# A change to a kernel

A Trainium2 kernel in Tile. Each change is traced through the code before it is run; then its result is given, and at the end why.

## The inputs

From the reference program:

~~~python
D_MODEL = 1024
BATCH = 1
SEQ = 1024
DEPTH = 2
MEM_LEN = 256
CHUNK = 64
NORM_EPS = 1e-6
GLA_HEADS = 4
GLA_DK = 64
GLA_DV = 96
GLA_RANK = 16
GLA_GATE_NORMALIZER = 16.0
GDN_HEADS = 4
GDN_DK = 96
GDN_DV = 96
GDN_CONV = 5
XA_HEADS = 4
XA_DH = 64
GLA_W = GLA_HEADS * GLA_DV
GDN_W = GDN_HEADS * GDN_DV
XA_W = XA_HEADS * XA_DH
MIX_W = GLA_W + GDN_W + XA_W
GDN_QKV_W = 2 * GDN_HEADS * GDN_DK + GDN_W
IN_SIZES = (
    GLA_HEADS * GLA_DK,
    GLA_HEADS * GLA_DK,
    GLA_W,
    GLA_W,
    2 * GLA_RANK,
    GDN_QKV_W,
    GDN_W,
    2 * GDN_HEADS,
    2 * GDN_HEADS,
    XA_W,
    XA_W,
)
IN_W = sum(IN_SIZES)
kernel_name = "hymba_gla_gdn_memxattn_encoder"
_drawn_inputs = setup_inputs
def setup_inputs(seed: int = 0) -> dict:
    key = jax.random.key(seed)
    ks = jax.random.split(key, 20)
    f32 = jnp.float32
    x = jax.random.normal(ks[0], (BATCH, SEQ, D_MODEL), f32)
    mem = jax.random.normal(ks[1], (BATCH, MEM_LEN, D_MODEL), f32)
    norm_w = 1.0 + 0.02 * jax.random.normal(ks[2], (DEPTH, D_MODEL), f32)
    w_in = jax.random.normal(ks[3], (DEPTH, D_MODEL, IN_W), f32) * D_MODEL ** -0.5
    gla_w2 = jax.random.normal(ks[4], (DEPTH, 2, GLA_RANK, GLA_HEADS * GLA_DK), f32) * GLA_RANK ** -0.5
    gla_b = 0.1 * jax.random.normal(ks[5], (DEPTH, 2, GLA_HEADS * GLA_DK), f32)
    gla_norm_w = 1.0 + 0.02 * jax.random.normal(ks[6], (DEPTH, GLA_DV), f32)
    gdn_conv_w = jax.random.normal(ks[7], (DEPTH, GDN_QKV_W, GDN_CONV), f32) * GDN_CONV ** -0.5
    gdn_a_log = jnp.log(jax.random.uniform(ks[8], (DEPTH, 2, GDN_HEADS), f32, 1.0, 16.0))
    dt = jnp.exp(jax.random.uniform(ks[9], (DEPTH, 2, GDN_HEADS), f32,
                                    math.log(1e-3), math.log(1e-1)))
    gdn_dt_bias = dt + jnp.log(-jnp.expm1(-dt))
    gdn_norm_w = 1.0 + 0.02 * jax.random.normal(ks[10], (DEPTH, GDN_DV), f32)
    mem_norm_w = 1.0 + 0.02 * jax.random.normal(ks[11], (DEPTH, D_MODEL), f32)
    xa_w_kv = jax.random.normal(ks[12], (DEPTH, D_MODEL, 2 * XA_W), f32) * D_MODEL ** -0.5
    xa_norm_w = 1.0 + 0.02 * jax.random.normal(ks[13], (DEPTH, XA_DH), f32)
    w_out = jax.random.normal(ks[14], (DEPTH, MIX_W, D_MODEL), f32) * MIX_W ** -0.5
    final_norm_w = 1.0 + 0.02 * jax.random.normal(ks[15], (D_MODEL,), f32)
    return {"x": x, "mem": mem, "norm_w": norm_w, "w_in": w_in, "gla_w2": gla_w2, "gla_b": gla_b,
            "gla_norm_w": gla_norm_w, "gdn_conv_w": gdn_conv_w, "gdn_a_log": gdn_a_log,
            "gdn_dt_bias": gdn_dt_bias, "gdn_norm_w": gdn_norm_w, "mem_norm_w": mem_norm_w,
            "xa_w_kv": xa_w_kv, "xa_norm_w": xa_norm_w, "w_out": w_out, "final_norm_w": final_norm_w}
def setup_inputs(seed=0):
    import zlib
    import numpy as np
    out = dict(_drawn_inputs(seed))
    spreads = {}
    factors = {'gla_b': 2.705,
     'gla_norm_w': 5.671,
     'gdn_norm_w': 6.135,
     'mem_norm_w': 5.153,
     'xa_norm_w': 7.341,
     'final_norm_w': 2.86}
    for name, (base, spread) in spreads.items():
        noise = np.random.default_rng([zlib.crc32(name.encode()), seed]).standard_normal(out[name].shape)
        drawn = base * np.exp(spread * noise) if base else spread * noise
        out[name] = __import__('jax').numpy.asarray(drawn.astype(out[name].dtype))
    for name, factor in factors.items():
        out[name] = (out[name] * factor).astype(out[name].dtype)
    return out
~~~

## The kernel

This version passes the check below. Parts that the changes do not touch are left out, as marked.

~~~python
import math
import numpy as np
import concourse.bass as bass
import concourse.tile as tile
from concourse import mybir
from concourse.masks import make_identity
F32 = mybir.dt.float32
F32R = mybir.dt.float32r
I32 = mybir.dt.int32
BF16 = mybir.dt.bfloat16
AF = mybir.ActivationFunctionType
ALU = mybir.AluOpType
AX = mybir.AxisListType
MT = bass.MemoryType
P = 128
T = 1024
D = 1024
DEPTH = 2
NT = 8
KT = 8
HEADS = 4
HD = 96
GK = 64
MEM = 256
EPS = 1e-6
IN_W = 3376
C_GQ, C_GK, C_GV, C_GZ, C_LR = 0, 256, 512, 896, 1280
C_QKV, C_DZ, C_DB, C_DA, C_XQ, C_XZ = 1312, 2464, 2848, 2856, 2864, 3120
NEG = -30000.0
FILL = 2300
LAG = 2
PRE_D = 24
INV0 = 20000
INV = 6000
CUT = 30
MIX0 = 4
DEN0 = 3
ORD = (4, 3, 5, 2, 6, 1, 7, 0)
class Kern:
    def __init__(self, tc, a, out):
        self.tc = tc
        self.nc = tc.nc
        self.a = a
        self.out = out
        self.flip = 0
    def pool(self, name, bufs=1, side=None, space=None):
        kw = dict(name=name, bufs=bufs)
        if space is not None:
            kw["space"] = space
        if space is not MT.DRAM:
            kw["reuse_waits"] = "tile"
        if side is not None:
            kw["side"] = side
        cm = self.tc.tile_pool(**kw)
        p = cm.__enter__()
        p_close = lambda: cm.__exit__(None, None, None)
        return p, p_close
    def act(self, out, in_, func=AF.Copy, **kw):
        return self.nc.scalar.activation(out, in_, func, **kw)
    def tt(self, out, a, b, op):
        return self.nc.vector.tensor_tensor(out, a, b, op=op)
    def ptt(self, out, a, b, op):
        return self.nc.gpsimd.tensor_tensor(out, a, b, op=op)
    def pin(self, i):
        self.tc.keep_in_program_order(i)
        return i
    def mat(self, *args, **kw):
        return self.pin(self.nc.tensor.matmul(*args, **kw))
    def tpose(self, *args, **kw):
        return self.pin(self.nc.tensor.transpose(*args, **kw))
    def sigmoid(self, out, x):
        self.act(out, x, AF.Exp, scale=-1.0)
        self.act(out, out, AF.Ln, bias=self.epsb(1.0, out))
        self.act(out, out, AF.Exp, scale=-1.0)
    def evac(self, out, in_):
        self.flip ^= 1
        if self.flip:
            self.act(out, in_)
        else:
            self.nc.vector.tensor_copy(out, in_)
    def rstd(self, out, ss, n, eps=EPS, mul=1.0):
        m2 = 1.0 / (mul * mul)
        self.act(out, ss, AF.Ln, scale=m2 / n, bias=self.epsb(m2 * eps, out))
        self.act(out, out, AF.Exp, scale=-0.5)
    def epsb(self, v, like):
        n = like.shape[0]
        return self.consts[round(v, 12)][0:n, :]
    def setup(self):
        nc = self.nc
        nc.scalar.preload_act_table_set("natural_log_exp_and_others")
        self.C, c0 = self.pool("C", side="left")
        C = self.C
        self.ident = C.tile([P, P], F32, name="ident")
# ... lines 94 to 96 left out
        for v in (EPS, EPS * HD, 1.0):
            key = round(v, 12)
            if key not in self.consts:
                t = C.tile([P, 1], F32, name=f"cst{len(self.consts)}")
                nc.vector.memset(t, v)
                self.consts[key] = t
        self.gB = C.tile([P, P], F32, name="gB")
        self.egc = C.tile([P, NT, 8], F32, name="egc")
        self.ekend = C.tile([P, NT, 8], F32, name="ekend")
        self.dec = C.tile([P, 2, NT, 8], F32, name="dec")
        self.nalog = C.tile([P, 8], F32, name="nalog")
        self.dtb = C.tile([P, 8], F32, name="dtb")
        self.convw = C.tile([P, 9, 5], F32, name="convw")
        self.onw = C.tile([P, KT], F32, name="onw")
        self.M = [C.tile([P, 4, NT, 64], F32, name=f"M{d}") for d in range(2)]
        self.DR, c1 = self.pool("DR", space=MT.DRAM)
        self.PS, c2 = self.pool("PS", space=MT.PSUM)
        self.closers = [c2, c1, c0]
    def psum(self, **bufs):
        p, close = self.pool("PX", space=MT.PSUM)
        self.PX, self.bufs = p, bufs
        return close
    def ps(self, tag, shape):
        tag = self.alias.get(tag, tag)
        if tag == "mm":
            return self.mm(shape)
        return self.PX.tile(shape, F32, tag=tag, name=tag, bufs=self.bufs[tag])
    def mm(self, shape=(P, 512)):
        return self.PS.tile(list(shape), F32, tag="mm", name="mm", bufs=2)
    def tr(self, shape=(P, 4, 128)):
        return self.ps("tr", list(shape))
    def split_w(self, pool, src, shape, tag, bufs):
        hi = pool.tile(shape, F32R, tag=tag + "h", name=tag + "h", bufs=bufs)
        raw = pool.tile(shape, F32, tag=tag + "l", name=tag + "r", bufs=bufs + 1)
        lo = pool.tile(shape, F32R, tag=tag + "l", name=tag + "l", bufs=bufs + 1)
        self.nc.sync.dma_start(raw, src)
        self.act(hi, raw)
        self.ptt(lo, raw, hi.bitcast(F32), ALU.subtract)
        return hi, lo
    def mm3(self, out, ah, al, bh, bl, first, last):
        mm = self.mat
        mm(out, ah, bh, start=first, stop=False)
        mm(out, ah, bl, start=False, stop=False)
        mm(out, al, bh, start=False, stop=last)
    def layer(self, l, xin, xout):
        self.sa, self.sb = ("left", "right") if l % 2 == 0 else ("right", "left")
        self.phase_norm(l, xin)
        self.phase_proj(l)
        self.phase_mix(l, xin, xout)
    def norm_rows(self, x, w_bc, out, junk, ss):
        self.act(junk, x, AF.Square, accum_out=ss)
        self.rstd(ss, ss, x.shape[-1])
        self.nc.vector.scalar_tensor_tensor(out, x, ss[:, 0:1], w_bc, op0=ALU.mult, op1=ALU.mult)
    def phase_norm(self, l, xin):
        nc = self.nc
        a = self.a
        self.Hp, self.closeH = self.pool("H", side=self.sa)
        self.W, self.closeW = self.pool("W", side=self.sa)
        N0, closeN0 = self.pool("N0", side=self.sb)
        self.Hh, self.Hl = [[None, None] for _ in range(4)], [[None, None] for _ in range(4)]
        for h in range(2):
            for k in range(4):
                self.Hh[k][h] = self.Hp.tile([P, 2, 512], F32R, name=f"Hh{k}{h}")
                self.Hl[k][h] = self.Hp.tile([P, 2, 512], F32R, name=f"Hl{k}{h}")
        self.lr_d = self.DR.tile([32, T], F32, tag="lrd", name="lr_d")
        closePX = self.psum(tr=2)
        x0 = N0.tile([P, D], F32, name="x0")
        nw = N0.tile([P, D], F32, name="nw")
        junk = N0.tile([P, D], BF16, name="junk")
        xs = {}
        def load(t):
            xs[t] = x0 if t == ORD[0] else N0.tile([P, D], F32, tag="x", name="x", bufs=3)
            nc.sync.dma_start(xs[t], xin[t])
# ... lines 170 to 174 left out
        for k in range(4):
            hi = N0.tile([P, 2, 432], F32R, name=f"w0h{k}")
            raw = N0.tile([P, 2, 432], F32, tag=f"w0l{k + 1}", name=f"w0r{k}", bufs=1)
            ks = slice(2 * k, 2 * k + 2)
            nc.sync.dma_start(raw[:, :, 48:432], win[:, ks, C_GV:C_GV + 384])
            nc.sync.dma_start(raw[:, :, 0:32], win[:, ks, C_LR:C_LR + 32])
            nc.sync.dma_start(raw[:, :, 32:48], win[:, ks, C_DB:C_DB + 16])
            w0h.append(hi)
            w0r.append(raw)
        self.ba = N0.tile([P, NT, 16], F32, name="ba")
        nc.sync.dma_start(self.convw, a["gdn_conv_w"][l].rearrange("(f p) j -> p f j", p=P))
# ... lines 186 to 190 left out
        self.vg = self.DR.tile([NT, P, 384], F32, tag="vg", name="vg")
        lr_tok = N0.tile([P, NT, 32], F32, name="lr_tok")
        def rows(t):
# ... lines 194 to 196 left out
            ss = N0.tile([P, 1], F32, tag="ss", name="ss", bufs=2)
            self.norm_rows(x, nw, x, junk, ss)
            for g in range(2):
# ... lines 200 to 203 left out
                for j in range(2):
# ... lines 205 to 207 left out
                    self.tt(self.Hl[kp][half][:, :, cs], src,
                            self.Hh[kp][half][:, :, cs].bitcast(F32), ALU.subtract)
        def first(t):
            half, tt = t // 4, t % 4
            cs = slice(tt * 128, tt * 128 + 128)
            p0 = self.mm()
            for kp in range(4):
                for j in range(2):
                    self.mm3(p0[:, 0:432], self.Hh[kp][half][:, j, cs], self.Hl[kp][half][:, j, cs],
                             w0h[kp][:, j, :], w0l[kp][:, j, :], kp + j == 0, kp == 3 and j == 1)
            nc.vector.tensor_copy(self.ba[:, t, :], p0[:, 32:48])
            nc.vector.tensor_copy(lr_tok[:, t, :], p0[:, 0:32])
            v_sb = N0.tile([P, 384], F32, tag="v_sb", name="v_sb", bufs=2)
# ... lines 221 to 224 left out
        for k in range(4):
            self.act(w0h[k], w0r[k])
            lo = N0.tile([P, 2, 432], F32R, tag=f"w0l{k}", name=f"w0l{k}", bufs=1)
            self.tt(lo, w0r[k], w0h[k].bitcast(F32), ALU.subtract)
            w0l.append(lo)
        for t in range(NT):
            if t + 2 < NT:
# ... lines 232 to 238 left out
        for g in range(2):
# ... lines 240 to 242 left out
            lr = N0.tile([32, 4, P], F32, tag="lr", name="lr", bufs=2)
# ... lines 244 to 248 left out
    def gates_a(self, N0):
# ... lines 250 to 256 left out
        def sm(name):
            return N0.tile([P, NT, 8], F32, name=name)
        e = sm("g_e")
        self.act(e, b_, AF.Exp, scale=-1.0)
# ... lines 261 to 266 left out
        self.act(y, y, AF.Exp, scale=-1.0)
# ... lines 268 to 282 left out
    def gates_b(self, N0):
        nc = self.nc
        g, beta = self.g, self.beta
        def tri(name, base, cm, pat):
            t = N0.tile([P, P], F32, name=name)
            nc.gpsimd.memset(t, 0.0)
            for h in range(2):
                s = slice(h * 64, h * 64 + 64)
                nc.gpsimd.memset(t[s, s], 1.0)
                nc.gpsimd.affine_select(
                    out=t[s, s], in_=t[s, s], pattern=[[pat, 64]],
                    compare_op=ALU.is_ge, fill=0.0, base=base, channel_multiplier=cm)
            return t
# ... lines 296 to 300 left out
        for h in range(2):
            t = N0.tile([P, P], F32, name=f"half{h}")
# ... lines 303 to 320 left out
        rows = N0.tile([64, 2, P], F32, name="rows")
        self.act(rows[:, 0, :], pt[0:64, 0, :])
        self.act(rows[:, 1, :], pt[0:64, 0, :], AF.Exp)
        self.gcr_d = self.DR.tile([NT, 8, P], F32, tag="gcr", name="gcr_d")
        self.row_d = self.DR.tile([NT, 8, P], F32, tag="rowd", name="row_d")
        nc.sync.dma_start(self.gcr_d.rearrange("t i c -> (t i) c"), rows[:, 0, :])
        nc.sync.dma_start(self.row_d.rearrange("t i c -> (t i) c"), rows[:, 1, :])
    def start_dense(self, l):
        self.qg = self.DR.tile([2, P, T], F32, tag="qg", name="qg")
        self.kg = self.DR.tile([2, P, T], F32, tag="kg", name="kg")
        self.xq = self.DR.tile([2, P, T], F32, tag="xq", name="xq")
        self.zT = self.DR.tile([8, P, T], F32, tag="zT", name="zT")
# ... lines 333 to 342 left out
        self.dense = self.dense_gen(l, items)
        self.tiles = 0
# ... lines 345 to 347 left out
        split = lambda i: self.split_w(self.W, win[:, :, items[i][0]:items[i][0] + 128], [P, KT, 128], "w", 2)
# ... lines 349 to 367 left out
    def pull(self, ns):
        while ns > 0:
            c = next(self.dense, None)
            if c is None:
                return
            ns -= c
    def upto(self, tiles):
        while self.tiles < tiles:
            next(self.dense)
    def spill(self, dst, func=AF.Copy, scale=1.0):
        st = {}
        def sink(half, ps):
            if half == 0:
                st["s"] = self.W.tile([P, T], F32, tag="sp", name="sp", bufs=1)
            s = st["s"]
            sh = s[:, half * 512:half * 512 + 512]
            if func == AF.Silu:
                self.act(sh, ps)
                g = self.W.tile([P, 512], F32, tag="sg", name="sg", bufs=1)
# ... lines 387 to 393 left out
    def conv_sink(self, f):
        nc = self.nc
        st = {}
        def sink(half, ps):
            if half == 0:
                st["pad"] = pad = self.ST.tile([P, T + 4], F32, tag="pad", name="pad", bufs=2)
                st["acc"] = self.ST.tile([P, T], F32, tag="acc", name="acc", bufs=3)
# ... lines 401 to 413 left out
    def conv_t(self, f, dst):
        acc = self.conv_out.pop(f)
        for g in range(2):
            ps = self.tr()
            for j in range(4):
                t = g * 4 + j
                self.tpose(ps[:, j, :], acc[:, t * 128:t * 128 + 128], self.ident)
            self.evac(dst[:, g * 4:g * 4 + 4, :], ps)
    def l2norm(self, ST, tok, mul):
        for g in range(4):
            v = tok[:, g * 2:g * 2 + 2, :].rearrange("p t (h d) -> p (t h) d", h=4)
            sq = ST.tile([P, T], F32, tag="acc", name="sq", bufs=3)[:, 0:8 * HD].rearrange("p (t d) -> p t d", d=HD)
            ss = ST.tile([P, 8], F32, tag="ssq", name="ssq", bufs=2)
            self.act(sq, v, AF.Square)
            self.nc.vector.tensor_reduce(ss, sq, op=ALU.add, axis=AX.X)
            self.rstd(ss, ss, 1.0, mul=mul)
            self.tt(v, v, ss.unsqueeze(2).to_broadcast([P, 8, HD]), ALU.mult)
    def back_t(self, tok, h, dst):
        nc = self.nc
        for g in range(2):
            ps = self.tr()
            for j in range(4):
                self.tpose(ps[0:HD, j, :], tok[:, g * 4 + j, h * HD:h * HD + HD], self.ident)
            self.evac(dst[:, g * 512:g * 512 + 512].rearrange("p (a b) -> p a b", a=4), ps[0:HD])
    def phase_proj(self, l):
# ... lines 439 to 441 left out
        ST = self.ST
        KTp, closeKT = self.pool("KT", side=self.sb)
        closePX = self.psum(tr=2, cp=2, kv=2)
        N = self.decays(GC)
        self.kv_d = self.DR.tile([2, NT, P, 384], F32, tag="kvd", name="kv_d")
        self.qd_d = self.DR.tile([2, HD, 4, T], F32, tag="qdd", name="qd_d")
        kT = [KTp.tile([HD, T], F32, name=f"kT{h}") for h in range(4)]
        qT = KTp.tile([HD, 4, T], F32, name="qT")
        tok = lambda: ST.tile([P, NT, 384], F32, tag="tok", name="tok", bufs=1)
        def v_out(i):
            v = ST.tile([P, NT, P], F32, tag="v_t", name="v_t", bufs=1)
            self.conv_t(6 + i, v)
            nc.sync.dma_start(self.kv_d[1, :, :, i * 128:i * 128 + 128].rearrange("t p c -> p t c"), v)
        U = 1290
# ... lines 456 to 482 left out
        for h in range(4):
            self.back_t(q_tok, h, qT[:, h, :])
            for d in range(2):
                row = ST.tile([P, T], F32, tag="acc", name="row", bufs=3)[0:HD]
                nc.sync.dma_start(row.rearrange("p (t c) -> p t c", t=NT),
                                  self.row_d[:, d * 4 + h].unsqueeze(0).to_broadcast([HD, NT, P]))
                self.ptt(row, row, qT[:, h, :], ALU.mult)
                nc.sync.dma_start(self.qd_d[d, :, h], row)
            self.pull(U)
        for _ in self.phase_a(N, kT, qT, KTp):
            self.pull(U)
        closeKT()
        self.closeST()
        SX, self.closeSX = self.pool("SX", side=self.sb)
        for g in self.invert(l, N, SX):
            self.pull(g)
        closePX()
    def decays(self, GC):
        nc = self.nc
        cap = GC.tile([P, 2, 64], F32, name="cap")
# ... lines 503 to 509 left out
        N = GC.tile([P, 4, NT, 2, 64], F32, name="N")
        gsrc = self.gcr_d.rearrange("t (d h) (f c) -> h f (t d) c", d=2, f=2)
        for h in range(4):
# ... lines 513 to 518 left out
            bshape = [P, NT, 2, 64]
            self.ptt(r, r, gcs.unsqueeze(3).to_broadcast(bshape), ALU.subtract)
            self.tt(r, r, cap.unsqueeze(1).to_broadcast(bshape), ALU.min)
            self.act(r, r, AF.Exp)
            self.ptt(r, r, bts.unsqueeze(3).to_broadcast(bshape), ALU.mult)
        return N
    def phase_a(self, N, kT, qT, SA):
        nc = self.nc
        qkd = self.DR.tile([4, P, NT, 2, 64], F32, tag="qkd", name="qkd")
        self.qkd = qkd
        for h in range(4):
            qk = SA.tile([P, NT, 2, 64], F32, tag="qk", name="qk", bufs=2)
            for g in range(2):
# ... lines 532 to 541 left out
                e = N[:, h, ts]
                self.tt(qk[:, ts], ps[:, :, 1, :].unsqueeze(2).to_broadcast(sh), e, ALU.mult)
                self.tt(e, ps[:, :, 0, :].unsqueeze(2).to_broadcast(sh), e, ALU.mult)
                yield
            nc.sync.dma_start(qkd[h], qk)
    def invert(self, l, N, SX):
        nc = self.nc
        U = SX.tile([P, 2, 32, 32], F32, name="U")
        kv = self.mem_kv(l, SX)
        next(kv)
        Nv = N.rearrange("p h t d (e c) -> p d e (h t) c", e=2)
        turn = lambda v, d: v.rearrange("p s c -> p c s") if d == 0 else v
# ... lines 554 to 557 left out
        X = SX.tile([P, 2, 32, 32], F32, name="X")
# ... lines 559 to 562 left out
        X2 = SX.tile([P, 2, 32, n2], F32, name="X2")
# ... lines 564 to 566 left out
        for j in range(31, 0, -1):
            c0 = max(j - CUT, 0)
            w = n2 - c0
            tmp = SX.tile([P, 2, 32, n2], F32, tag="tmp2", name="tmp2", bufs=1)
            tv = tmp[:, :, 0:j, 0:w]
            sh = [P, 2, j, w]
            self.ptt(tv, U[:, :, 0:j, j:j + 1].to_broadcast(sh), X2[:, :, j:j + 1, c0:].to_broadcast(sh), ALU.mult)
            self.ptt(X2[:, :, 0:j, c0:], X2[:, :, 0:j, c0:], tv, ALU.subtract)
        for j in range(CUT - 1, 0, -1):
            w = CUT - j
            tmp = SX.tile([P, 2, 256], F32, tag="tmp", name="tmp", bufs=1)
            tv = tmp[:, :, 0:j * w].rearrange("p b (s c) -> p b s c", s=j)
            sh = [P, 2, j, w]
            self.tt(tv, U[:, :, 0:j, j:j + 1].to_broadcast(sh), X[:, :, j:j + 1, j:CUT].to_broadcast(sh), ALU.mult)
            self.tt(X[:, :, 0:j, j:CUT], X[:, :, 0:j, j:CUT], tv, ALU.subtract)
        self.act(X[:, :, :, CUT:], X2)
        FT = [SX.tile([P, 4, NT, 32], F32, name=f"FT{d}") for d in range(2)]
        fl = lambda v: v.rearrange("p h t c -> p (h t) c")
        for d in range(2):
            M = self.M[d]
# ... lines 587 to 596 left out
        for g in range(2):
# ... lines 598 to 609 left out
            Y = SX.tile([P, 4, 4, 32], F32, tag="Y", name="Y", bufs=2)
# ... lines 611 to 621 left out
            for d in range(2):
                for f in range(2):
                    rf = f * 64 + d * 32
                    oc = slice((1 - d) * 32, (1 - d) * 32 + 32)
                    self.act(self.M[d][rf:rf + 32, :, g * 4:g * 4 + 4, oc], pz[rf:rf + 32], scale=-1.0)
            yield 1290
    def phase_mix(self, l, xin, xout):
        self.closeSX()
        self.closeGC()
        OA, closeOA = self.pool("OA", side=self.sb)
        MP, closeMP = self.pool("MP", side=self.sb)
        GP, closeGP = self.pool("GP", side=self.sb)
        closePX = self.psum(cp=2, R=1, pt=1, x=2)
        self.alias = {"ga": "x", "gb": "x", "tr": "x", "gx": "x"}
        self.oacc = [OA.tile([P, 384], F32, name=f"oa{t}") for t in range(NT)]
# ... lines 637 to 641 left out
        for _ in self.chain(MP):
            self.block += 1
            for t in range(NT):
                if t not in self.ready_at and self.tails[0] > 2 * t + 1 and self.tails[1] > 2 * (NT - 1 - t) + 1:
                    self.ready_at[t] = self.block + LAG
            ns += FILL
            while ns > 0:
                c = next(fill, 0)
                if not c:
                    ns = 0
                ns -= c
# ... lines 653 to 656 left out
        for _ in fill:
# ... lines 658 to 664 left out
    def filler(self, l, xin, xout, GP, closeGP):
        pre = self.gla_pre(l, GP)
        done = 0
        for i in range(24):
            next(pre, None)
            yield 500
            if i == 1:
                for _ in range(DEN0):
                    next(self.dense, None)
                    yield 1290
            while done < (i + 1) * PRE_D // 24 and next(self.dense, None) is not None:
                done += 1
                yield 1290
        for _ in pre:
            yield 500
        closeGP()
        self.open_mix()
        mixer = self.mixes()
        gated = 0
        for _ in range(MIX0):
            next(self.dense, None)
            yield 1290
        left = (23 - self.tiles) * 8 - 2
        done = 0
        for i in range(24):
            next(mixer)
            yield 700
            while done < (i + 1) * left // 24 and next(self.dense, None) is not None:
                done += 1
                yield 1290
        for c in self.dense:
            yield c
        self.closeW()
        self.closeH()
        self.open_out(l)
        ready = lambda i: (i < NT and self.mixed > i and
                           self.block >= self.ready_at.get(ORD[i], 1 << 30))
        can_mix = lambda: self.mixed < min(gated + 3, NT)
        for i in range(NT + 1):
            g = None
            if i:
                t = ORD[i - 1]
                if i < NT:
                    x = self.OB.tile([P, D], F32, tag="xr", name="xr", bufs=1)
                else:
                    x = self.OX.tile([P, D], F32, tag="big", name="xr", bufs=2)
                self.nc.sync.dma_start(x, xin[t])
                for u, _ in enumerate(self.out_tile(self.OB, t, x, xout)):
                    yield 1290
                    if can_mix():
                        next(mixer, None)
                        yield 700
                    if g is None and ready(i):
                        g = self.gate_tile(self.OG, ORD[i])
                        next(g)
                    elif g and u in (4, 6):
                        next(g)
                        yield 400
            while i < NT and g is None:
                if ready(i):
                    g = self.gate_tile(self.OG, ORD[i])
                    next(g)
                    for _ in range(2):
                        if can_mix():
                            next(mixer, None)
                        yield FILL
                elif can_mix():
                    next(mixer, None)
                    yield 700
                else:
                    yield 0
            if g:
                for _ in g:
                    yield 400
                    if can_mix():
                        next(mixer, None)
                        yield 700
                gated += 1
        for _ in mixer:
            pass
    def open_mix(self):
        self.OX, self.closeOX = self.pool("OX", side=self.sb)
        self.xa_setup(self.OX)
        self.gla_setup(self.OX)
        self.om, self.loaded = {}, {}
        self.mixed = 0
        self.mix_load(ORD[0])
    def open_out(self, l):
        nc = self.nc
        self.OG, self.closeOG = self.pool("OG", side=self.sb)
        self.OB, self.closeOB = self.pool("OB", side=self.sa)
        nc.sync.dma_start(self.onw, self.a["o_norm_w"][l])
        fw = self.OB.tile([P, D], F32, name="fw")
        self.load_wout(l, self.OB)
        self.fw = None
        if l == DEPTH - 1:
            self.fw = fw
            nc.sync.dma_start(fw, self.a["final_norm_w"].to_broadcast([P, D]))
    def mix_load(self, t):
        self.loaded[t] = self.xa_load(self.OX, t), self.gla_load(self.OX, t)
    def mixes(self):
        for i, t in enumerate(ORD):
            o = self.om[t] = self.OX.tile([P, 640], F32, tag="o", name="o", bufs=3)
            xl, gl = self.loaded.pop(t)
            x = self.xa_tile(self.OX, xl, o[:, 384:640])
            g = self.gla_tile(self.OX, gl, o[:, 0:384])
            for j, u in enumerate((x, g, x, g, x, x, g, x)):
                next(u, None)
                if j == 6 and i + 1 < NT:
                    self.mix_load(ORD[i + 1])
                if j == 7:
                    self.mixed = i + 1
                yield
    def prep_load(self, MP, d, t):
        kv = MP.tile([P, 2, 384], F32, tag="kv", name="kv", bufs=2)
        self.nc.sync.dma_start(kv, self.kv_d[:, t].rearrange("k p c -> p k c"))
        return kv
    def prep(self, MP, d, t, kv):
        nc = self.nc
        ds = slice(d * 4, d * 4 + 4)
        M = self.M[d]
        qk = MP.tile([P, 4, 64], F32, tag="qk", name="qkt", bufs=4)
# ... lines 787 to 790 left out
        ke = MP.tile([P, 4, HD], F32, tag="ke", name="ke", bufs=2)
        self.ptt(ke, kt, b4(self.egc[:, t, ds]), ALU.mult)
        kend = MP.tile([P, 4, HD], F32, tag="kend", name="kend", bufs=4)
        self.ptt(kend, kt, b4(self.ekend[:, t, ds]), ALU.mult)
        self.nMb ^= 1
        Mb = self.Mb[self.nMb]
        for f in range(2):
            r = slice(f * 64, f * 64 + 64)
            self.act(Mb[r, :, r], M[r, :, t, :])
        return dict(kend=kend, qk=qk, ke=ke, vt=vt, Mb=Mb)
    def prep_units(self, MP, d, t, p):
        nc = self.nc
        ke, vt, Mb = p["ke"], p["vt"], p["Mb"]
        u = MP.tile([P, 4, HD], F32, tag="u", name="u", bufs=3)
        wq = MP.tile([HD, 4, 2, P], F32, tag="wq", name="wq", bufs=3)
        nc.sync.dma_start(wq.rearrange("p h f c -> p h (f c)")[:, :, 64:192], self.qd_d[d, :, :, t * 128:t * 128 + 128])
        p.update(u=u, wq=wq)
        def units():
            pu = self.ps("pt", [P, 4, HD])
            for h in range(4):
                self.mat(pu[:, h, :], Mb[:, h, :], vt[:, h, :], start=True, stop=True)
            self.evac(u, pu)
            yield
            pw = self.ps("pt", [HD, 4, P])
            for h in range(4):
                self.mat(pw[:, h, :], ke[:, h, :], Mb[:, h, :], start=True, stop=True)
            self.evac(wq.rearrange("p h f (a c) -> p h (f a) c", a=2)[:, :, 0:4:3, :],
                      pw.rearrange("p h (f c) -> p h f c", f=2))
            yield
        return units()
    def chain(self, MP):
        S = [None, None]
        self.nMb = 0
        self.Mb = [MP.tile([P, 4, P], F32, name=f"Mb{i}") for i in range(2)]
# ... lines 825 to 833 left out
        tile_of = lambda d, i: i if d == 0 else NT - 1 - i
        def ahead():
            if order:
                d, i = order.pop(0)
                loads[(d, i)] = self.prep_load(MP, d, tile_of(d, i))
        def scale(d, i):
            if i < NT:
                preps[(d, i)] = self.prep(MP, d, tile_of(d, i), loads.pop((d, i)))
        def load(d, i):
            if i < NT:
                units.append(self.prep_units(MP, d, tile_of(d, i), preps[(d, i)]))
        def unit():
            while units:
                if next(units[0], 1) is None:
                    return
                units.pop(0)
        st = [{}, {}]
        def head(d, n):
# ... lines 852 to 857 left out
            if S[d] is not None:
# ... lines 859 to 861 left out
                vn = MP.tile([P, 4, HD], F32, tag=f"vn{d}", name="vn", bufs=1)
                self.tt(vn[r], pp["u"][r], cp[r], ALU.subtract)
                vnr = vn[r]
                if n < 2 * NT - 1:
                    dS = MP.tile([HD, 4, HD], F32, tag=f"S{d}", name=f"S{d}", bufs=2)
                    dec = self.dec[0:HD, f, t, d * 4:d * 4 + 4]
                    self.ptt(dS, S[d], dec.unsqueeze(2).to_broadcast([HD, 4, HD]), ALU.mult)
                    st[d]["dS"] = dS
            st[d].update(cp=cp, vnr=vnr, first=S[d] is None)
        def tail(d, n):
            pp = preps[(d, n // 2)]
# ... lines 873 to 877 left out
            if n < 2 * NT - 1:
                R = self.ps("R", [P, 4, HD])
                for h in range(4):
                    self.mat(R[0:HD, h, :], pp["kend"][r, h, :], vnr[:, h, :], start=True, stop=True)
                if first:
                    Sn = MP.tile([HD, 4, HD], F32, tag=f"S{d}", name=f"S{d}", bufs=2)
# ... lines 884 to 888 left out
            for h in range(4):
                self.mat(cp[ro, h, :], pp["qk"][r, h, :], vnr[:, h, :],
                         start=first and h == 0, stop=h == 3, skip_group_check=True)
            oa = self.oacc[t][r]
            if (t, f) not in arrived:
                arrived.add((t, f))
                self.act(oa.rearrange("p (h d) -> p h d", h=4), cp[ro])
            else:
                og = MP.tile([P, 4, HD], F32, tag="og", name="og", bufs=1)
# ... lines 898 to 900 left out
        N2 = 2 * NT
        ahead(), ahead()
        scale(0, 0)
        load(0, 0)
        yield
        while units:
            unit()
            yield
        ahead()
        for n in range(N2 + 2):
            if n % 2 == 0:
                scale(1, n // 2), scale(0, n // 2 + 1)
            if n < N2:
                head(0, n)
# ... lines 915 to 924 left out
            if 0 < n <= N2:
                head(1, n - 1)
                while units:
                    unit()
                if n % 2:
                    ahead(), ahead()
                yield
            if n % 2 == 0:
                load(1, n // 2), load(0, n // 2 + 1)
    def gla_pre(self, l, G):
        nc = self.nc
        a = self.a
        one = G.tile([P, 512], F32, name="one")
        nc.gpsimd.memset(one, 1.0)
        nc.gpsimd.memset(one[:, 0:512:128], 0.0)
        lrT = G.tile([32, T], F32, name="lrT")
        nc.sync.dma_start(lrT, self.lr_d)
        w2 = G.tile([32, 2, 256], F32, name="w2")
# ... lines 943 to 945 left out
        gb = G.tile([P, 2, 2], F32, name="gb")
        nc.sync.dma_start(gb, a["gla_b"][l].rearrange("d (q p) -> p d q", p=P))
        self.ge_d = self.DR.tile([4, 2, P, T], F32, tag="ged", name="ge_d")
        self.s_d = self.DR.tile([NT, 4, P, HD], F32, tag="sd", name="s_d")
        groups = [(pr, d, hf) for pr in range(2) for d in range(2) for hf in ((0, 1), (1, 0))[d]]
        st = {}
        def gate(pr, d, hf):
            fresh = hf == d
            if fresh:
                st["pm", pr, d] = G.tile([P, NT], F32, tag="pm", name="pm", bufs=2)
                st["pl", pr, d] = G.tile([P, NT], F32, tag="pl", name="pl", bufs=2)
                st["f", pr, d] = G.tile([P, NT], F32, tag="ff", name="ff", bufs=2)
            pm, pl, f = (st[x, pr, d] for x in ("pm", "pl", "f"))
            cs = slice(hf * 512, hf * 512 + 512)
            qk = G.tile([P, 2, 512], F32, tag="qkin", name="qkin", bufs=1)
# ... lines 961 to 965 left out
            m = G.tile([P, 512], F32, tag="gm", name="gm", bufs=1)
            nc.vector.tensor_scalar(m, ps, bias, 0.0, op0=ALU.add, op1=ALU.min)
            e = G.tile([P, 512], F32, tag="ge", name="ge", bufs=1)
# ... lines 969 to 972 left out
            pc = G.tile([P, 512], F32, tag="gp", name="gp", bufs=1)
# ... lines 974 to 987 left out
            qe = G.tile([P, 2, 512], F32, tag="qe", name="qe", bufs=3)
# ... lines 989 to 996 left out
            else:
                f0, f1 = ((1, 5), (5, 8))[hf]
                self.tt(f[:, f0:f1], pl[:, f0:f1], pm[:, f0 - 1:f1 - 1], ALU.add)
            self.act(f[:, f0:f1], f[:, f0:f1], AF.Exp, scale=1.0 / 16)
            st["qe"] = st.get("qe", []) + [qe]
        def state(pr, d, hf):
            qe = st["qe"].pop(0)
            f = st["f", pr, d]
            U = st.pop("U", None) if hf != d else None
            v = G.tile([P, 4, 2, HD], F32, tag="gv", name="gv", bufs=1)
# ... lines 1007 to 1013 left out
            kt = G.tile([P, 4, P], F32, tag="kt", name="kt", bufs=1)
            self.evac(kt, kp)
            yield
            R = self.ps("gx", [P, 4, HD])
# ... lines 1018 to 1022 left out
            sb = G.tile([P, 4, HD], F32, tag="sb", name="sb", bufs=1)
            for t in order:
                j = t % 4
                if U is not None:
                    tp = t - 1 if d == 0 else t + 1
                    nc.vector.tensor_scalar(sb[:, j, :], U, f[:, tp:tp + 1], None, op0=ALU.mult)
                else:
                    nc.gpsimd.memset(sb[:, j, :], 0.0)
                Un = G.tile([P, HD], F32, tag="U", name="U", bufs=2)
                if U is None:
                    nc.vector.tensor_copy(Un, R[:, j, :])
                else:
                    self.tt(Un, R[:, j, :], sb[:, j, :], ALU.add)
                U = Un
# ... lines 1037 to 1051 left out
    def gla_setup(self, G):
        nc = self.nc
        self.mask = []
        for nm, cm, pat in (("mF", -1, 1), ("mB", 1, -1)):
            m = G.tile([P, P], F32, name=nm)
            nc.gpsimd.memset(m, 1.0)
            nc.gpsimd.affine_select(out=m, in_=m, pattern=[[pat, P]], compare_op=ALU.is_ge, fill=0.0,
                                    base=0, channel_multiplier=cm)
            self.mask.append(m.bitcast(I32))
        self.Ab = [G.tile([P, 4, P], F32, name=f"A{d}") for d in range(2)]
        for d in range(2):
            nc.gpsimd.memset(self.Ab[d], 0.0)
    def gla_load(self, G, t):
        nc = self.nc
        qk = G.tile([P, 4, 2, P], F32, tag="gqk", name="gqk", bufs=1)
        nc.sync.dma_start(qk.rearrange("p h e c -> p (h e) c"),
                          self.ge_d[:, :, :, t * 128:t * 128 + 128].rearrange("h e p c -> p (h e) c"))
        vt = G.tile([P, 4, HD], F32, tag="gv", name="gv", bufs=1)
        nc.sync.dma_start(vt.rearrange("p h d -> p (h d)"), self.vg[t])
        S = G.tile([P, 4, HD], F32, tag="gS", name="gS", bufs=1)
        nc.sync.dma_start(S, self.s_d[t].rearrange("h p c -> p h c"))
        return qk, vt, S
    def gla_tile(self, G, loaded, o):
        qk, vt, S = loaded
# ... lines 1076 to 1082 left out
        A = G.tile([P, 4, P], F32, tag="As", name="As", bufs=1)
# ... lines 1084 to 1090 left out
    def mem_kv(self, l, XP):
        nc = self.nc
        a = self.a
        mT = XP.tile([P, KT, MEM], F32, name="mT")
        mw = XP.tile([P, D], F32, name="mw")
        return self.mem_units(l, XP, mT, mw)
    def mem_units(self, l, XP, mT, mw):
        nc = self.nc
# ... lines 1099 to 1102 left out
        for m in range(2):
            x = XP.tile([P, D], F32, tag="mx", name="mx", bufs=2)
            nc.sync.dma_start(x, a["mem"][0, m * 128:m * 128 + 128, :])
            junk = XP.tile([P, D], BF16, tag="junk", name="mj", bufs=1)
            ss = XP.tile([P, 1], F32, tag="ss", name="mss", bufs=2)
            self.act(junk, x, AF.Square, accum_out=ss)
            self.rstd(ss, ss, D)
            self.act(x, x, scale=ss[:, 0:1])
            self.ptt(x, x, mw, ALU.mult)
            xs.append(x)
        yield 0
# ... lines 1114 to 1121 left out
        self.mkv = self.DR.tile([P, 4, MEM], F32, tag="mkv", name="mkv")
        kv = XP.tile([P, 4, MEM], F32, tag="mx", name="kv", bufs=2)
        for e in range(2):
            ps = [self.ps("kv", [P, MEM]) for _ in range(2)]
            for c in range(2):
                w = XP.tile([P, 4, 256], F32, tag="wkv", name="wkv", bufs=2)
                nc.sync.dma_start(w, wkv[:, 4 * c:4 * c + 4, e * 256:e * 256 + 256])
                for j in range(4):
                    k = 4 * c + j
                    for i in range(2):
                        if e == 0:
                            x, y = w[:, j, i * 128:i * 128 + 128], mT[:, k, :]
                        else:
                            x, y = mT[:, k, i * 128:i * 128 + 128], w[:, j, :]
                        self.mat(ps[i], x, y, start=k == 0, stop=k == KT - 1)
                yield 1290
            for i in range(2):
                self.act(kv[:, e * 2 + i, :], ps[i])
        nc.sync.dma_start(self.mkv, kv)
    def xa_setup(self, XP):
        mkv = XP.tile([P, 4, MEM], F32, name="mkv")
        self.nc.sync.dma_start(mkv, self.mkv)
        self.mkT, self.mv = mkv[:, 0:2, :], mkv[:, 2:4, :]
    def xa_load(self, XP, t):
        xq = XP.tile([P, 2, P], F32, tag="xq", name="xq", bufs=1)
        self.nc.sync.dma_start(xq, self.xq[:, :, t * 128:t * 128 + 128].rearrange("q p c -> p q c"))
        return xq
    def xa_tile(self, XP, xq, o):
        nc = self.nc
        mkT, mv = self.mkT, self.mv
        sc = 64 ** -0.5
        pe = XP.tile([P, 4, MEM], F32, tag="big", name="pe", bufs=2)
        sm = XP.tile([P, 4], F32, tag="xsm", name="xsm", bufs=2)
        mx = XP.tile([P, 4], F32, tag="xmx", name="xmx", bufs=2)
        for hh in range(2):
# ... lines 1157 to 1161 left out
            nc.vector.tensor_reduce(mx[:, hs], psc, op=ALU.max, axis=AX.X)
            nc.vector.tensor_scalar(mx[:, hs], mx[:, hs], -sc, None, op0=ALU.mult)
            for pr in range(2):
                i = hh * 2 + pr
                self.act(pe[:, i, :], psc[:, pr, :], AF.Exp, scale=sc, bias=mx[:, i:i + 1],
                         accum_out=sm[:, i:i + 1])
            yield
        nc.vector.reciprocal(sm, sm)
        pT = XP.tile([P, 4, 2, P], F32, tag="big", name="pT", bufs=2)
# ... lines 1171 to 1183 left out
        self.tt(o.rearrange("p (q h d) -> p h q d", q=2, h=2),
                po.rearrange("p (h q) d -> p h q d", h=2),
                sm.rearrange("p (h q) -> p h q", h=2).unsqueeze(3).to_broadcast([P, 2, 2, 64]), ALU.mult)
        yield
    def load_wout(self, l, pool):
        nc = self.nc
        wo = self.a["w_out"][l].rearrange("(k p) c -> p k c", p=P)
        self.wo = [[None] * KT for _ in range(2)]
        LAG_W = 6
        raws = []
        def raw(i):
            if i + LAG_W < 2 * KT:
                return pool.tile([P, 512], F32, tag=f"wol{i + LAG_W}", name=f"wor{i}", bufs=1)
            j = i + LAG_W - 2 * KT
            if j % 2 == 0:
                tag, n, where = (("xr", 1, pool), ("oh", 2, self.OG), ("ol", 2, self.OG))[j // 2]
                raws.append(where.tile([P, D], F32, tag=tag, name=f"wor{i}", bufs=n))
            return raws[-1][:, j % 2 * 512:j % 2 * 512 + 512]
        for c in range(2):
            for k in range(KT):
                i = c * KT + k
                hi = pool.tile([P, 512], F32R, name=f"woh{c}{k}")
                r = raw(i)
                lo = pool.tile([P, 512], F32R, tag=f"wol{i}", name=f"wol{i}", bufs=1)
                nc.sync.dma_start(r, wo[:, k, c * 512:c * 512 + 512])
                self.act(hi, r, scale=self.onw[:, k:k + 1])
                nc.vector.scalar_tensor_tensor(lo, r, self.onw[:, k:k + 1], hi.bitcast(F32),
                                               op0=ALU.mult, op1=ALU.subtract)
                self.wo[c][k] = (hi, lo)
    def gate_tile(self, OX, t):
        nc = self.nc
        om, oa = self.om.pop(t), self.oacc[t]
        z = OX.tile([P, KT, P], F32, tag="z", name="z", bufs=1)
        nc.sync.dma_start(z, self.zT[:, :, t * 128:t * 128 + 128].rearrange("k p c -> p k c"))
        sq = self.OX.tile([P, D], F32, tag="big", name="osq", bufs=2)
        ss = OX.tile([P, 12], F32, tag="oss", name="oss", bufs=2)
        self.act(sq[:, 0:640], om, AF.Square)
        self.act(sq[:, 640:1024], oa, AF.Square)
        h4 = lambda v: v.rearrange("p (h d) -> p h d", h=4)
        groups = ((om[:, 0:384], sq[:, 0:384], ss[:, 0:4]), (oa, sq[:, 640:1024], ss[:, 8:12]),
                  (om[:, 384:640], sq[:, 384:640], ss[:, 4:8]))
        for _, q, s in groups:
            nc.vector.tensor_reduce(s, h4(q), op=ALU.add, axis=AX.X)
        nc.vector.tensor_scalar(ss[:, 4:8], ss[:, 4:8], HD / 64.0, None, op0=ALU.mult)
        self.rstd(ss, ss, HD)
        for v, _, s in groups:
            self.tt(h4(v), h4(v), s.unsqueeze(2).to_broadcast([P, 4, v.shape[1] // 4]), ALU.mult)
        cols = [v[:, c:c + 128] for v, _, _ in groups for c in range(0, v.shape[1], 128)]
        yield
        oh = OX.tile([P, KT, P], F32R, tag="oh", name="oh", bufs=2)
        ol = OX.tile([P, KT, P], F32R, tag="ol", name="ol", bufs=2)
        self.oT = getattr(self, "oT", {})
        self.oT[t] = (oh, ol)
        for g in range(2):
            gs = slice(g * 4, g * 4 + 4)
            ps = self.tr()
            for j in range(4):
                k = g * 4 + j
                self.tpose(ps[:, j, :], cols[k], self.ident)
            self.tt(z[:, gs, :], ps, z[:, gs, :], ALU.mult)
            self.act(oh[:, gs, :], z[:, gs, :])
            self.ptt(ol[:, gs, :], z[:, gs, :], oh[:, gs, :].bitcast(F32), ALU.subtract)
            yield
    def out_tile(self, OX, t, x, xout):
        nc = self.nc
        oh, ol = self.oT.pop(t)
        for c in range(2):
            cs = slice(c * 512, c * 512 + 512)
            ps = self.mm()
            for k in range(KT):
                wh, wl = self.wo[c][k]
                self.mm3(ps, oh[:, k, :], ol[:, k, :], wh, wl, k == 0, k == KT - 1)
                if k % 2 and k < KT - 1:
                    yield
            self.tt(x[:, cs], ps, x[:, cs], ALU.add)
            yield
        if self.fw is not None:
            junk = self.OX.tile([P, D], F32, tag="big", name="ojunk", bufs=2)
            fs = OX.tile([P, 1], F32, tag="ofs", name="ofs", bufs=2)
            self.norm_rows(x, self.fw, x, junk, fs)
        (nc.gpsimd if t == ORD[-1] else nc.scalar).dma_start(xout[t], x)
def build(tc, a, out):
# ... lines 1266 to 1269 left out
    for l in range(DEPTH):
        if l == DEPTH - 1:
            dst = xo
        else:
            dst = k.DR.tile([NT, P, D], F32, name=f"xres{l}")
# ... lines 1275 to 1278 left out
_INS = ["x", "mem", "norm_w", "w_in", "gla_w2", "gla_b", "gdn_conv_w", "gdn_a_log", "gdn_dt_bias",
        "mem_norm_w", "xa_w_kv", "w_out", "final_norm_w"]
def kernel(**inputs):
# ... lines 1282 to 1287 left out
    onw = _np.concatenate([_np.tile(inputs["gla_norm_w"], (1, 4)), _np.tile(inputs["gdn_norm_w"], (1, 4)),
                           _np.tile(inputs["xa_norm_w"], (1, 4))], axis=1)
    ins["o_norm_w"] = _np.ascontiguousarray(onw.reshape(DEPTH, KT, P).transpose(0, 2, 1))
    ins["final_norm_w"] = ins["final_norm_w"].reshape(1, D)
    nc = _bacc.Bacc("TRN2", target_bir_lowering=False, num_devices=1)
    arrays, aps = {}, {}
    for name, arr in ins.items():
        arrays[f"in_{name}_dram"] = arr
        aps[name] = nc.dram_tensor(f"in_{name}_dram", arr.shape, _mybir.dt.from_np(arr.dtype),
                                   kind="ExternalInput").ap()
    out = nc.dram_tensor("out_0_dram", (1, T, D), _mybir.dt.float32, kind="ExternalOutput").ap()
    with _tile.TileContext(nc, schedule_with_timeline_sim=True) as tc:
        build(tc, aps, out)
    r = _run(nc, [arrays], core_ids=[0])
    return r.results[0]["out_0_dram"]
~~~

## The check

Each version is built for the chip and then run in the instruction-level simulator with its race detector on. The run must end, and the outputs must be finite and agree with the reference within bounds. A version can fail by a data race, a semaphore race, a deadlock, NaN or inf, wrong values, a read of memory that it has not written, or a refusal by the build. The simulator fills memory that was never written with NaN and refuses most reads of bytes that still belong to an earlier tile. Tile gives a tile its slot at its first write; tiles of one tag take their slots in the order in which the code first writes them, while other ready work may be reordered; a deadlock over slots is found when the kernel is built.

## Change 1, to the kernel above

~~~diff
--- before.py
+++ after.py
@@ -27,13 +27,16 @@
 C_GQ, C_GK, C_GV, C_GZ, C_LR = 0, 256, 512, 896, 1280
 C_QKV, C_DZ, C_DB, C_DA, C_XQ, C_XZ = 1312, 2464, 2848, 2856, 2864, 3120
 NEG = -30000.0
-FILL = 2300
+FILL = 1500
 LAG = 2
 PRE_D = 24
 INV0 = 20000
 INV = 6000
 CUT = 30
-MIX0 = 4
+MIX0 = 5
+MIXN = 16
+GAP0 = 2
+WPM = 4
 DEN0 = 3
 ORD = (4, 3, 5, 2, 6, 1, 7, 0)
 class Kern:
@@ -686,17 +689,24 @@
             yield 1290
         left = (23 - self.tiles) * 8 - 2
         done = 0
-        for i in range(24):
+        for i in range(MIXN):
             next(mixer)
             yield 700
-            while done < (i + 1) * left // 24 and next(self.dense, None) is not None:
+            while done < (i + 1) * left // MIXN and next(self.dense, None) is not None:
                 done += 1
                 yield 1290
         for c in self.dense:
             yield c
         self.closeW()
         self.closeH()
-        self.open_out(l)
+        wout = self.open_out(l)
+        for _ in range(24 - MIXN):
+            for _ in range(WPM):
+                next(wout, None)
+            next(mixer)
+            yield 700
+        while self.wo[0][KT - 1] is None:
+            next(wout)
         ready = lambda i: (i < NT and self.mixed > i and
                            self.block >= self.ready_at.get(ORD[i], 1 << 30))
         can_mix = lambda: self.mixed < min(gated + 3, NT)
@@ -709,7 +719,11 @@
                 else:
                     x = self.OX.tile([P, D], F32, tag="big", name="xr", bufs=2)
                 self.nc.sync.dma_start(x, xin[t])
+                for _ in range(2):
+                    next(wout, None)
                 for u, _ in enumerate(self.out_tile(self.OB, t, x, xout)):
+                    for _ in range(2):
+                        next(wout, None)
                     yield 1290
                     if can_mix():
                         next(mixer, None)
@@ -740,6 +754,10 @@
                         next(mixer, None)
                         yield 700
                 gated += 1
+                if i == 0:
+                    for _ in range(GAP0):
+                        next(mixer, None)
+                        yield 700
         for _ in mixer:
             pass
     def open_mix(self):
@@ -755,11 +773,11 @@
         self.OB, self.closeOB = self.pool("OB", side=self.sa)
         nc.sync.dma_start(self.onw, self.a["o_norm_w"][l])
         fw = self.OB.tile([P, D], F32, name="fw")
-        self.load_wout(l, self.OB)
         self.fw = None
         if l == DEPTH - 1:
             self.fw = fw
             nc.sync.dma_start(fw, self.a["final_norm_w"].to_broadcast([P, D]))
+        return self.load_wout(l, self.OB)
     def mix_load(self, t):
         self.loaded[t] = self.xa_load(self.OX, t), self.gla_load(self.OX, t)
     def mixes(self):
@@ -1199,17 +1217,30 @@
                 tag, n, where = (("xr", 1, pool), ("oh", 2, self.OG), ("ol", 2, self.OG))[j // 2]
                 raws.append(where.tile([P, D], F32, tag=tag, name=f"wor{i}", bufs=n))
             return raws[-1][:, j % 2 * 512:j % 2 * 512 + 512]
-        for c in range(2):
-            for k in range(KT):
-                i = c * KT + k
-                hi = pool.tile([P, 512], F32R, name=f"woh{c}{k}")
-                r = raw(i)
-                lo = pool.tile([P, 512], F32R, tag=f"wol{i}", name=f"wol{i}", bufs=1)
-                nc.sync.dma_start(r, wo[:, k, c * 512:c * 512 + 512])
-                self.act(hi, r, scale=self.onw[:, k:k + 1])
-                nc.vector.scalar_tensor_tensor(lo, r, self.onw[:, k:k + 1], hi.bitcast(F32),
-                                               op0=ALU.mult, op1=ALU.subtract)
-                self.wo[c][k] = (hi, lo)
+        tiles = [raw(i) for i in range(2 * KT)]
+        def fetch(i):
+            c, k = divmod(i, KT)
+            nc.sync.dma_start(tiles[i], wo[:, k, c * 512:c * 512 + 512])
+        def split(i):
+            c, k = divmod(i, KT)
+            r = tiles[i]
+            hi = pool.tile([P, 512], F32R, name=f"woh{c}{k}")
+            lo = pool.tile([P, 512], F32R, tag=f"wol{i}", name=f"wol{i}", bufs=1)
+            self.act(hi, r, scale=self.onw[:, k:k + 1])
+            nc.vector.scalar_tensor_tensor(lo, r, self.onw[:, k:k + 1], hi.bitcast(F32),
+                                           op0=ALU.mult, op1=ALU.subtract)
+            self.wo[c][k] = (hi, lo)
+        ahead = 2
+        for i in range(KT + ahead):
+            fetch(i)
+            if i >= ahead:
+                split(i - ahead)
+            yield
+        for i in range(KT + ahead, 2 * KT):
+            fetch(i)
+        for i in range(KT, 2 * KT):
+            split(i)
+            yield
     def gate_tile(self, OX, t):
         nc = self.nc
         om, oa = self.om.pop(t), self.oacc[t]
~~~

### Trace

1. The diff, hunk by hunk.
   - Constants: `FILL` 2300→1500, `MIX0` 4→5, new `MIXN=16`, `GAP0=2`, `WPM=4`.
   - First mixing loop: 24→16 trips, with the dense quota scaled by `MIXN`.
   - After `closeW`/`closeH`: `wout = self.open_out(l)`, then 8 trips of four `next(wout, None)` and one `next(mixer)`, then a `while` on `self.wo[0][7]`.
   - Output loop: extra `next(wout, None)` calls, and two mixer steps after i==0.
   - `open_out`: returns the `load_wout` generator, with the `fw` DMA now in front of it.
   - `load_wout`: the views of all 16 raw tiles are made first; fetch and split become separate steps. Tags touched: `wol*`, `xr`, `oh`, `ol`. Names touched: `woh*`.

2. Is `self.wo` set before it is read? The generator body starts at its first `next`, which is in trip 0 of the 8-trip loop, before `while self.wo[0][KT - 1] is None`. The first loop of the generator has KT+2 = 10 yields. Yield 1 follows fetch 0, yield 3 follows fetch 2 and split 0, and yield 10 follows fetch 9 and split 7. The 11th `next` does fetches 10 to 15 and split 8; the 18th does split 15. The 8 trips offer 32 calls, so all 16 splits are traced in trip 4 (calls 17 to 20). The `while` body, whose `next(wout)` has no default, never runs. Both later groups of `next(wout, None)` find an exhausted generator. `out_tile` reads only filled pairs.

3. Do the raw and lo tiles of one tag keep their order? `raw(i)` for i = 0..9 has tag `wol6`..`wol15`, bufs=1; `lo` i has tag `wol{i}`.
   - First: lo0 takes `wol0`, which no raw uses.
   - Middle: lo6 needs raw0's slot. Raw0 is last read by split 0 and lo6 is written in split 6.
   - Last: lo15 needs raw9, read in split 9.
   - At split 0 the fetches 0, 1 and 2 have been traced, in slots `wol6` to `wol8`, apart from `wol0`.

   Each release precedes its reuse, with no dependency backwards. A slot is given at first write, so creating the list early reserves nothing and does not change the order inside a tag.

4. Raws 10 to 15: j=0 makes the `xr` tile, j=1 returns its upper half; j=2,3 use `oh`, j=4,5 use `ol`. The comprehension runs in ascending order, so `raws[-1]` is the right tile each time. Each half is written by its fetch before its split reads it. The next `xr` user is `x` at i=1, and the next `oh`/`ol` users are in `gate_tile`; all are traced after split 15. With bufs=2, gate 0 takes the second slot and gate 1 waits for raws 12 to 15, whose readers are earlier. No wait points forwards.

5. `self.onw`: its DMA is traced in `open_out` before any `next(wout)`, and Tile orders the splits behind it. Layer 1's rewrite follows layer 0's last split in the trace. Inside `open_out`, `fw` moves only relative to the weights, and its reader is still `norm_rows` in `out_tile`. The operands of the ACT and VectorE split instructions are unchanged and all in SBUF.

6. Do the mixer loads still come after the dense spills that they read? `mix_load(ORD[0])` is in `open_mix`, before the `MIX0` pulls, and the dense work ahead of it (`DEN0` and `PRE_D`) is unchanged. The load for `ORD[1]` is traced in the 7th mixer step. By then 5 + 6·left//16 pulls have run there, against 4 + 6·left//24, with `left` at most one smaller. Dense is at least as far along. After 16 steps `for c in self.dense` drains the rest, before any gate reads `zT`. Item order inside `dense_gen` is left out, but no read moves earlier relative to it.

7. Does opening OG and OB while mixing continues cost space or break the pool order? OX, then OG, lie on side `sb`; OB is on `sa`, after `closeW` and `closeH`. In the old version OX also stayed open beside OG and OB, with the same tags and sizes. OX therefore keeps its footprint while mixer tile 2 is made. The peak set is the same, and the pools still close in stack order.

8. Mixer count: 16+8 = 24 steps is three tiles, leaving `mixed == 3`. At i=0 `can_mix` is 3 < 3, false. After gate 0, `gated` is 1 and `GAP0` advances j=0 and j=1 of the fourth tile. The fourth `o` tile (bufs=3) needs `om[ORD[0]]` released. Its readers, through the transposes of `cols`, have all been traced by then, since `for _ in g` ran the gate to its end.

9. Could the shifted phase at i=1 deadlock tag `big` (bufs=2)? `pe`, `pT` and `osq` share it, and TensorE instructions are pinned in program order. `out_tile` yields u = 0..7, so the mixer now runs j=2 at u=0, through j=7 at u=5, then stops because 4 < 4 is false.
   - Gate made at u=0: `osq` falls after j=2, beside `pe`. `pT`, written in a later unit, waits only for the gate's Squares and reductions. These depend on `om` and `oacc`, traced before, and on no later TensorE instruction.
   - Gate made at u=2, after j=4: its transposes are traced at u=4, after j=5 and j=6.
   - Gate made at u=4 or later: `osq` is traced after j=6, and its transposes at u=6 or later, after j=7.

   The danger is a gate transpose standing before remaining reads of `pe`. The score units are j=0 and j=2; the transposes of `pe` are in left-out lines of `xa_tile`, whose units are j=4, 5 and 7. A use of `pe` as late as j=7 would be unusual, since `po` follows it. The old alignment placed gate transposes after j=4 and j=6, the earlier of which is stricter than the new after-j=6.

10. PSUM tag `x`, bufs=2: the gate's `tr` tiles now come after j=6 and after j=7. After j=6 is a position that the old trace also used, at u=6; after j=7 the mixer tile is finished. At i≥2 the mixer starts a tile at u=0 as before. Holds inside `gla_tile` are left out, but no new insertion between j=4 and j=6 arises at i=1.

11. `FILL` = 1500 lets the chain run further ahead of the filler. Can `ready` stay false for ever? `ready_at` entries are set in the chain loop as `self.block + LAG`, and a false `ready` yields 0, which ends that block's filling. What releases the last tiles after the chain is in lines 653 to 656, left out; no verdict rests on them. On rough cost `gla_pre` with its dense pulls alone takes about 47000 before the out phase in both versions, and mixing and the remaining dense work follow. The same regime therefore likely applies. A gate made later only moves behind completed chain tails.

12. Weighing: the riskiest new access is the fetch of raws 10 to 15 into slots shared with `xr`, `oh` and `ol`, together with the shifted gate/mixer interleave. The first is closed by the 32 calls of `for _ in range(WPM)`, which finish all splits before the first gate. The second is closed by the hand run of i=1, apart from the hidden holds. Arithmetic and operands are unchanged. The forecast is a pass, with slot deadlock as the residual risk.

Verdict before the run: it passes the check (chance of passing: 86 in 100).

### Result

The version passed the check.

## Why change 1 passed

A near version deadlocked:

~~~text
DeadlockException: Deadlock detected!
Tile wor10_4865 (needed by I-5059, InstDMACopy from kernel.py::1223) is waiting for a slot of tag 'xr' of pool 'OB' (bufs=1); all of that tag's slots are held by xr_5057.
Tile gqk_5362 (needed by I-5363, InstDMACopy from kernel.py::1085) is waiting for a slot of tag 'gqk' (without tag= or offset=, a tile's tag is its name) of pool 'OX' (bufs=1); all of that tag's slots are held by gqk_4937.
Tile gv_5364 (needed by I-5365, InstDMACopy from kernel.py::1088) is waiting for a slot of tag 'gv' (without tag= or offset=, a tile's tag is its name) of pool 'OX' (bufs=1); all of that tag's slots are held by gv_4939.
[cut]
~~~

From that version to this one:

~~~diff
--- before.py
+++ after.py
@@ -35,7 +35,7 @@
 CUT = 30
 MIX0 = 5
-MIXN = 20
-GAP0 = 0
-WPM = 2
+MIXN = 16
+GAP0 = 2
+WPM = 4
 DEN0 = 3
 ORD = (4, 3, 5, 2, 6, 1, 7, 0)
~~~

The place most likely to break was the `xr` slot (bufs=1) in pool OB, shared by raw 10 and the residual tile `x`. The rule comes from the check and the message: a slot is taken at first write, not at the `tile()` call. So `tiles = [raw(i) for i in range(2 * KT)]` reserves nothing.

`load_wout` yields 18 times. Call 11 does fetches 10 to 15, and call 18 does split 15. The passing version offers (24 − 16) × 4 = 32 calls before the output loop, so raw 10 is written and read before `nc.sync.dma_start(x, xin[t])`.

The near version offers (24 − 20) × 2 = 8 calls. The `while self.wo[0][KT - 1] is None` loop adds two, and stops at call 10, one short of fetch 10. At i=1 `x` is written first and takes the slot; the following `next(wout, None)` traces fetch 10. That is the message: wor10_4865 waits for the slot held by xr_5057. `x` is released only after the c=1 half, whose matmuls need `self.wo[1]`, including the split of raw 10. That closes the cycle.

The waits of gqk_5362 and gv_5364 are likely consequences, through mixer matmuls pinned behind the blocked ones. The kernel before the change was protected because `open_out` ran the whole of `self.load_wout(l, self.OB)`.

On a chip. No chip run of this version is shown, and a pass in the simulator leaves that open.

The trace in hindsight. The forecast was right. Steps 2 and 4 decided it: all 16 splits are traced by call 18 of 32, before the next `xr` user. Step 12 names this sharing and the `WPM` calls that close it.

Step 6 gives no ground for "with `left` at most one smaller": by `left = (23 - self.tiles) * 8 - 2`, one more finished tile lowers `left` by 8. Its conclusion still held in this run.

Steps 9 and 10 rested on hidden lines of `xa_tile` and `gla_tile`. Step 11's claim that the same regime applies was a guess. The pass settles the doubts of steps 9 and 10 for this build only; the near version does not isolate `GAP0` or `FILL`.

To carry over. When a block of loads becomes a generator advanced in pieces, count the calls made before another user of a shared bufs=1 tag is first written. A loop that guarantees only part of the generator's work does not cover the fetches behind its exit condition.
